# A change to a kernel

A Trainium2 kernel in Tile. Each change is traced through the code before it is run; then its result is given, and at the end why.

## The inputs

From the reference program:

~~~python
D_MODEL = 1024
BATCH = 1
SEQ = 512
DEPTH = 2
HEAD_DIM = 64
A_GROUPS = 4
A_WIDTH = A_GROUPS * HEAD_DIM
A_CHUNK = 128
B_HEADS = 4
B_WIDTH = B_HEADS * HEAD_DIM
RET_CHUNK = 128
ROPE_BASE = 10000.0
C_HEADS = 8
C_KV_HEADS = 2
C_WIDTH = C_HEADS * HEAD_DIM
C_KV_WIDTH = C_KV_HEADS * HEAD_DIM
CMP_BLOCK = 32
CMP_STRIDE = 16
SEL_BLOCK = 64
N_SEL = 8
WINDOW = 512
Q_BLOCK = 128
D_MIX = A_WIDTH + B_WIDTH + C_WIDTH
IN_COLS = 2 * A_WIDTH + 4 * B_WIDTH + C_WIDTH + 6 * C_KV_WIDTH + 3 * C_HEADS
D_FF = 2816
CONV_WIDTH = 3
DN_ALPHA = (2 * DEPTH) ** 0.25
DN_BETA = (8 * DEPTH) ** -0.25
LN_EPS = 1e-5
NEG = -1e30
BIG = 1e30
kernel_name = 'hymba_style_gmlp_retnet_nsa_deepnorm_block'
_first_inputs = setup_inputs
_narrow_inputs = setup_inputs
~~~

The reference program's inputs, by name, type and shape:

~~~text
x: float32 [1, 512, 1024]
c: float32 [1, 1024]
w_ada: float32 [2, 1024, 6144]
b_ada: float32 [2, 6144]
w_in: float32 [2, 1024, 2840]
a_ln_g: float32 [2, 4, 64]
a_ln_b: float32 [2, 4, 64]
a_ws: float32 [2, 4, 128, 128]
a_bs: float32 [2, 4, 128]
b_gn_g: float32 [2, 4, 64]
b_gn_b: float32 [2, 4, 64]
c_pos_k: float32 [2, 32, 64]
c_w1_k: float32 [2, 2048, 64]
c_w2_k: float32 [2, 64, 64]
c_pos_v: float32 [2, 32, 64]
c_w1_v: float32 [2, 2048, 64]
c_w2_v: float32 [2, 64, 64]
w_out: float32 [2, 1024, 1024]
ln1_g: float32 [2, 1024]
ln1_b: float32 [2, 1024]
w_up: float32 [2, 1024, 5632]
conv_w: float32 [2, 3, 5632]
conv_b: float32 [2, 5632]
w_down: float32 [2, 2816, 1024]
ln2_g: float32 [2, 1024]
ln2_b: float32 [2, 1024]
~~~

## The kernel

This version passes the check below. Parts that the changes do not touch are left out, as marked.

~~~python
import math
from contextlib import ExitStack
import numpy as np
import concourse.bass as bass
import concourse.tile as tile
from concourse import mybir
from concourse._compat import with_exitstack
F32 = mybir.dt.float32
F32R = mybir.dt.float32r
BF16 = mybir.dt.bfloat16
AF = mybir.ActivationFunctionType
OP = mybir.AluOpType
AX = mybir.AxisListType
P = 128
S = 512
D = 1024
NT = S // P
KD = D // P
L = 2
HD = 64
IN_COLS = 2840
DFF = 2816
NFF = DFF // P
EPS = 1e-5
ALPHA = (2 * L) ** 0.25
NEG = -1e30
NCMP = 31
PB = 6
C_ZA, C_QB, C_KB, C_VB, C_GB = 0, 512, 768, 1024, 1280
C_QC, C_KCM, C_VCM, C_KSL, C_VSL, C_KWN, C_VWN = 1536, 2048, 2176, 2304, 2432, 2560, 2688
_TABS = [("ident", P), ("cs", NT * 64), ("zx", 8), ("cdec", 2),
         ("m01", 32), ("gmask", P), ("vm", 2), ("cmask", P), ("mcmp", S)]
TAB = {}
# ... lines 34 to 37 left out
NTAB = _o
UNDO = [float(np.exp(-P * np.log1p(-np.exp2(-5.0 - h)))) for h in range(4)]
KTAB = TAB["cmask"][0]
def _tables():
    t = np.zeros((P, NTAB), np.float32)
    def put(name, a):
        a0, a1 = TAB[name]
        t[:, a0:a1] = np.asarray(a, np.float32).reshape(P, a1 - a0)
# ... lines 46 to 70 left out
class Weights:
    AHEAD = 2
    def __init__(self, nc, pool, jobs):
        self.nc, self.pool, self.jobs = nc, pool, jobs
        self.i = 0
        self.raw = {}
        self.parts = {}
        self.slots = {}
    def load(self, i):
        if i >= len(self.jobs) or i in self.raw or i in self.parts:
            return
        t = self.pool.tile([P, 1024], F32, tag="wraw", name="wraw", bufs=3)
        for view, src in self.jobs[i][2]:
            self.nc.sync.dma_start(view(t), src)
        self.raw[i] = t
    def split(self, i):
        if i >= len(self.jobs) or i in self.parts:
            return
        key, n, srcs = self.jobs[i]
# ... lines 90 to 94 left out
        if key in self.slots:
            hi, lo = self.slots[key]()
        else:
            hi = self.pool.tile([P, 1024], F32R, tag="whi", name="whi", bufs=3)
            lo = self.pool.tile([P, 1024], F32R, tag="wlo", name="wlo", bufs=3)
# ... lines 100 to 106 left out
        self.parts[i] = (hi, lo)
    def next(self, key, ahead=AHEAD, loads=3):
        i = self.i
        assert self.jobs[i][0] == key, (self.jobs[i][0], key)
        self.i += 1
        self.split(i)
        r = self.parts.pop(i)
        self.parts[i] = None
        raw = r.__class__ is not tuple
        for j in range(i + 1, i + 1 + ahead):
            if j < len(self.jobs) and self.jobs[j][1] != "raw":
                for j2 in range(i + 1, j):
                    self.load(j2)
                self.split(j)
        for j in range(i + 1, i + 1 + loads - raw):
            self.load(j)
        return r
@with_exitstack
def tile_trunk(ctx, tc, I, tab, out, dbg=None, layers=L):
    nc = tc.nc
    V, A, G, T = nc.vector, nc.scalar, nc.gpsimd, nc.tensor
    const = ctx.enter_context(tc.tile_pool(name="const", bufs=1))
    wpool = ctx.enter_context(tc.tile_pool(name="w", bufs=2))
    pool = ctx.enter_context(tc.tile_pool(name="sb", bufs=1))
    psum = ctx.enter_context(tc.tile_pool(name="ps", bufs=8, space=bass.MemoryType.PSUM))
    def ps():
        return psum.tile([P, 512], F32, tag="ps", name="ps")
    def t2(dt=F32):
        return pool.tile([P, 512], dt, tag="t2", name="t2", bufs=4)
    def m4(name):
        return pool.tile([P, 1024], F32, tag="m4", name=name, bufs=5)
    def big(name, dt=F32):
        return pool.tile([P, 13 * P], dt, tag="big", name=name, bufs=4)
    def pt(dt=F32):
        return pool.tile([P, 512], dt, tag="p", name="pt", bufs=PB)
    def hA(name, dt=F32R):
        return pool.tile([P, 4, 512], dt, tag="hA", name=name, bufs=4)
    def hB(name, dt=F32R):
        return pool.tile([P, 4, 512], dt, tag="hB", name=name, bufs=3)
    def h4(name, dt=F32R):
        return pool.tile([P, 2, 512], dt, tag="h4", name=name, bufs=2)
    def show(name, ap):
        if dbg is not None and name in dbg:
            nc.sync.dma_start(dbg[name], ap)
    def mark(name):
        if dbg is not None and "_mark" in dbg:
            dbg["_mark"](nc, name)
    def sub(o, a, hi):
        V.tensor_tensor(o, a, hi.bitcast(F32), op=OP.subtract)
    jobs = []
    def in_src(l, c0, w):
        return I["w_in"][l].rearrange("(k p) n -> p k n", p=P)[:, :, c0:c0 + w]
    def job_cols(key, l, parts, k0=0, k1=KD):
        tot = sum(w for _, w in parts)
        kk = k1 - k0
        srcs = []
        off = 0
        for c0, w in parts:
            srcs.append((lambda t, off=off, w=w, tot=tot, kk=kk:
                         t[:, :kk * tot].rearrange("p (k n) -> p k n", k=kk)[:, :, off:off + w],
                         in_src(l, c0, w)[:, k0:k1, :]))
            off += w
        jobs.append((key, kk * tot, srcs))
    ADA_RUNS = {0: (0, D), 1: (3 * D, 4 * D), 2: (2 * D, 5 * D)}
    ADA_AT = [n for n in range(4, 60) if n % 8 != 7]
    def ada_jobs(l, bank):
        wa = I["w_ada"][l].rearrange("(p k) n -> p k n", k=KD)
        return [(("ada", l, bank, k, h), "raw", [(lambda t: t[:, :D], wa[:, k, c0:c0 + D])])
                for k in range(KD) for h, c0 in enumerate(ADA_RUNS[bank])] + [None, None]
    def job_tm(key, l, parts):
        for h in range(2):
            job_cols(key + (h,), l, parts, 4 * h, 4 * h + 4)
    def job_rows(key, ap, r0, ncol, c0, nr):
        srcs = [(lambda t: t[:, :nr * ncol].rearrange("p (k n) -> p k n", k=nr),
                 ap[r0:r0 + nr * P, c0:c0 + ncol].rearrange("(k p) n -> p k n", p=P))]
        jobs.append((key, nr * ncol, srcs))
    VGK = ((0, 3), (3, 6), (6, 8))
    for l in range(layers):
# ... lines 185 to 200 left out
        for n in range(32):
            if n % 8 in (0, 2):
                nm, c0 = (("rq", C_QB), ("rk", C_KB), ("rv", C_VB), ("rg", C_GB))[n // 8]
                h = n % 8 // 2
                job_cols((nm, l, h), l, [(c0, 256)], 4 * h, 4 * h + 4)
            if n in ADA_AT and aj:
                j = aj.pop(0)
                if j:
                    jobs.append(j)
        jobs.extend(j for j in aj if j)
        for cc in range(4):
            for h in range(2):
                job_rows(("wo", l, cc, h), I["w_out"][l], 512 * h, 256, cc * 256, 4)
        wu = I["w_up"][l]
        for ct in range(NFF):
            for b in range(2):
                job_rows(("up", l, ct, b), wu, 0, P, b * DFF + ct * P, KD)
        for kk in range(NFF):
            job_rows(("dn", l, kk), I["w_down"][l], kk * P, D, 0, 1)
    ws = Weights(nc, wpool, jobs)
    tb = const.tile([P, KTAB], F32, name="tb")
    nc.sync.dma_start(tb, tab[:, :KTAB])
# ... lines 223 to 225 left out
    def tabv(name):
        a, b = TAB[name]
        return tb[:, a:b]
    ident = tabv("ident")
    cs = tabv("cs").rearrange("p (c s f) -> p c s f", c=NT, s=2)
    identb = const.tile([P, P], BF16, name="identb")
    V.tensor_copy(identb, ident)
    cmaskb = const.tile([P, P], BF16, name="cmaskb")
    V.tensor_copy(cmaskb, tm_)
    mcmpb = const.tile([P, S], BF16, name="mcmpb")
    V.tensor_copy(mcmpb, tm2)
    mhalf = const.tile([P, 16], F32, name="mhalf")
    V.memset(mhalf, -0.5)
    cin = const.tile([P, KD], F32, name="cin")
    nc.sync.dma_start(cin, I["c"].rearrange("b (p k) -> p (b k)", k=KD))
    ce = const.tile([P, KD], F32, name="ce")
    A.activation(ce, cin, AF.Exp, scale=-1.0)
# ... lines 243 to 245 left out
    ones = const.tile([P, 32], F32, name="ones")
    V.memset(ones, 1.0)
    XA = const.tile([P, NT, D], F32, name="xa")
    X = [XA[:, t, :] for t in range(NT)]
    def bcast_row(dst, src):
        nc.sync.dma_start(dst, src[None, :].to_broadcast([P, src.shape[0]]))
    def ada_bank(l, bank):
        pm = ps()
        bt = ada_bias(l, bank)
        for k in range(KD):
            for h in range(2):
                raw = ws.next(("ada", l, bank, k, h))
                for a2 in range(2):
                    a = 2 * h + a2
                    T.matmul(pm[32 * a:32 * a + 32, :], ce[:, k:k + 1].to_broadcast([P, 32]), raw[:, a2 * 512:(a2 + 1) * 512],
                             start=(k == 0), stop=(k == KD - 1), tile_position=(0, 32 * a))
                yield
        yield from ada_finish(l, bank, pm, bt)
    def ada_dve(l, bank):
        accs = []
        bt = ada_bias(l, bank)
        for c0 in ADA_RUNS[bank]:
            acc = m4("acc")
            accs.append(acc)
            for k in range(KD):
                raw = big("araw")[:, :D]
                nc.gpsimd.dma_start(raw, I["w_ada"][l].rearrange("(p k) n -> p k n", k=KD)[:, k, c0:c0 + D])
                if k == 0:
                    V.tensor_scalar(acc, raw, ce[:, 0:1], None, op0=OP.mult)
                else:
                    V.scalar_tensor_tensor(acc, raw, ce[:, k:k + 1], acc, op0=OP.mult, op1=OP.add)
                yield
# ... lines 278 to 283 left out
    def ada_bias(l, bank):
        bt = pool.tile([P, 512], F32, tag="adab", name="adab", bufs=1)
        for a in range(4):
            c0 = ADA_RUNS[bank][a // 2] + 512 * (a % 2)
            nc.gpsimd.dma_start(bt[32 * a:32 * a + 32, :], I["b_ada"][l][None, c0:c0 + 512].to_broadcast([32, 512]))
        return bt
    def ada_finish(l, bank, pm, bt):
        ms = pool.tile([P, 512], F32, tag="modg", name="modg", bufs=1) if bank == 2 else bt
# ... lines 292 to 294 left out
        if bank != 2:
            pc = ps()
            for j in range(4):
                T.transpose(pc[:, j * P:(j + 1) * P], ms[:, j * P:(j + 1) * P], ident)
            res = pool.tile([P, 2, KD], F32, tag="modc", name="modc", bufs=3)
            V.tensor_copy(res.rearrange("p s (a j) -> p (s a) j", j=4),
                          pc.rearrange("p (j s x) -> p s j x", j=4, s=4)[:, :, :, 0])
            V.tensor_scalar(res[:, 1, :], res[:, 1, :], 1.0, None, op0=OP.add)
        ada_out[l, bank] = res
        yield
    ada_out = {}
    UP_HALVES = 1
    IN_HALVES = 2
    LAST = 4
    def ada_ahead(l):
        for bank in range(3):
            yield from ada_dve(l, bank)
    def run(g):
        for _ in g:
            pass
    def params(l):
        rows = t2()[:68, :P]
        for j, nm in enumerate(("ln1_g", "ln1_b", "ln2_g", "ln2_b")):
            nc.sync.dma_start(rows[8 * j:8 * j + 8, :], I[nm][l].rearrange("(k p) -> k p", p=P))
        for j, nm in enumerate(("c_pos_k", "c_pos_v")):
            nc.sync.dma_start(rows[32 + 16 * j:48 + 16 * j, :],
                              I[nm][l].rearrange("(m a) d -> m (a d)", a=2))
        nc.sync.dma_start(rows[64:68, :], I["a_bs"][l])
        cw = t2()[:44, :].rearrange("k (w p) -> k w p", w=4)
        nc.sync.dma_start(cw[:, 0:3, :], I["conv_w"][l].rearrange("w (k p) -> k w p", p=P))
        nc.sync.dma_start(cw[:, 3, :], I["conv_b"][l].rearrange("(k p) -> k p", p=P))
        pp = ps()
        T.transpose(pp[:, 0:68], rows, ident[:68, :68])
        for j in range(4):
            T.transpose(pp[:, 68 + 44 * j:112 + 44 * j], cw[:, j, :], ident[:44, :44])
        cols = pool.tile([P, 244], F32, tag="pcol", name="pcol", bufs=2)
        V.tensor_copy(cols, pp[:, :244])
        return dict(ln1g=cols[:, 0:8], ln1b=cols[:, 8:16], ln2g=cols[:, 16:24], ln2b=cols[:, 24:32],
                    pos=[cols[:, 32:48], cols[:, 48:64]], bs=cols[:, 64:68],
                    cw=cols[:, 68:244].rearrange("p (w k) -> p w k", w=4))
    def affine(mc, g=None, b=None):
        ab = pool.tile([P, 2, KD], F32, tag="ab", name="ab", bufs=1)
        if g is None:
            V.tensor_copy(ab[:, 0, :], mc[:, 1, :])
            V.tensor_copy(ab[:, 1, :], mc[:, 0, :])
        else:
            V.tensor_tensor(ab[:, 0, :], mc[:, 1, :], g, op=OP.mult)
            V.tensor_tensor(ab[:, 1, :], mc[:, 1, :], b, op=OP.mult)
            V.tensor_tensor(ab[:, 1, :], ab[:, 1, :], mc[:, 0, :], op=OP.add)
        return ab
    def to_h(t, src, ab, hh, hl):
        for q in range(2):
            pb = ps()
            for j in range(4):
                c = 4 * q + j
                T.transpose(pb[:, j * P:(j + 1) * P], src[:, c * P:(c + 1) * P], ident)
            h32 = t2()
            for j in range(4):
                c = 4 * q + j
                o, i = h32[:, j * P:(j + 1) * P], pb[:, j * P:(j + 1) * P]
                if j % 2:
                    A.activation(o, i, AF.Identity, bias=ab[:, 1, c:c + 1], scale=ab[:, 0, c:c + 1])
                else:
                    V.tensor_scalar(o, i, ab[:, 0, c:c + 1], ab[:, 1, c:c + 1], op0=OP.mult, op1=OP.add)
            A.copy(hh[q][:, :, t * P:(t + 1) * P], h32.rearrange("p (j n) -> p j n", j=4))
            parts = hl[q] if isinstance(hl[q], tuple) else (hl[q],)
            w = 4 // len(parts)
            for j, part in enumerate(parts):
                sub(part[:, :, t * P:(t + 1) * P],
                    h32.rearrange("p (j n) -> p j n", j=4)[:, w * j:w * j + w],
                    hh[q][:, w * j:w * j + w, t * P:(t + 1) * P])
    def mm3(o, lh, ll, rh, rl, first, last):
        T.matmul(o, lh, rh, start=first, stop=False)
        T.matmul(o, lh, rl, start=False, stop=False)
        T.matmul(o, ll, rh, start=False, stop=last)
    def hpart(h, k):
        t = h[k // 4]
        if isinstance(t, tuple):
            return t[k % 4 // 2][:, k % 2, :]
        return t[:, k % 4, :]
    def norm64(x, gt, bt_):
        xg = x.rearrange("p (n d) -> p n d", d=HD)
        ng = 8
        st = pool.tile([P, 4, ng], F32, tag="nst", name="nst", bufs=2)
        V.reduce_sum(st[:, 0, :], xg, axis=AX.X)
        V.tensor_scalar(st[:, 1, :], st[:, 0, :], -1.0 / HD, None, op0=OP.mult)
        V.tensor_tensor(xg, xg, st[:, 1, :, None].to_broadcast([P, ng, HD]), op=OP.add)
        sq = t2()
        A.activation(sq, x, AF.Square)
        V.reduce_sum(st[:, 2, :], sq.rearrange("p (n d) -> p n d", d=HD), axis=AX.X)
        V.tensor_scalar(st[:, 2, :], st[:, 2, :], 1.0 / HD, EPS, op0=OP.mult, op1=OP.add)
        G.tensor_tensor(st[:, 3, :], st[:, 2, :], mhalf[:, :ng], op=OP.pow)
        V.tensor_tensor(xg, xg, st[:, 3, :, None].to_broadcast([P, ng, HD]), op=OP.mult)
        xn = x.rearrange("p (n f) -> p n f", f=256)
        V.tensor_tensor(xn, xn, gt[:, None, :].to_broadcast([P, 2, 256]), op=OP.mult)
        V.tensor_tensor(xn, xn, bt_[:, None, :].to_broadcast([P, 2, 256]), op=OP.add)
    def compress_load(l):
        w1 = []
        for nm in ("c_w1_k", "c_w1_v"):
            w = big("w1")[:, :1024].rearrange("p (m e) -> p m e", m=16)
            nc.sync.dma_start(w, I[nm][l].rearrange("(m p) e -> p m e", p=P))
            w1.append(w)
        w2 = pool.tile([64, 2, P], F32, tag="cw2", name="cw2", bufs=1)
        nc.sync.dma_start(w2[:, 0, 0:64], I["c_w2_k"][l])
        nc.sync.dma_start(w2[:, 0, 64:128], I["c_w2_k"][l])
        nc.sync.dma_start(w2[:, 1, 0:64], I["c_w2_v"][l])
        return w1, w2
    def compress_in(pk, pos):
        F = big("F")[:, :1024].rearrange("p (h g n m) -> p h g n m", h=2, g=2, n=32)
        for h in range(2):
            for g in range(2):
                for a in range(2):
                    src = pk[64 * g:64 * g + 64, :].rearrange("p (n m a) -> p a n m", n=32, a=2)[:, a]
                    V.tensor_tensor(F[64 * a:64 * a + 64, h, g], src,
                                    pos[64 * a:64 * a + 64, None, 8 * h:8 * h + 8].to_broadcast([64, 32, 8]),
                                    op=OP.add)
        return F
    def compress_mm(F, w1):
        pc = ps()
        for m in range(16):
            h = m // 8
            T.matmul(pc[:64, :62], w1[:, m, :], F[:, h, :, h:h + 31, m % 8], start=(m == 0), stop=(m == 15))
        return pc
    for l in range(layers):
        mark(f"{l}ada")
        if l == 0:
            hh = [hA("hh0"), hA("hh1")]
            hl = [hA("hl0"), hA("hl1")]
        else:
            hh, hl = nxt_h
        def fm(key, o, halves=False):
            wh, wl = ws.next(key)
            for n0, n1 in (((0, 256), (256, 512)) if halves else ((0, 512),)):
                for k in range(KD):
                    c = slice(k * P, (k + 1) * P)
                    mm3(o[:, n0:n1], wh[:, c], wl[:, c], hpart(hh, k)[:, n0:n1], hpart(hl, k)[:, n0:n1],
                        k == 0 and n0 == 0, k == KD - 1 and n1 == 512)
        def tm(wt, o, t, n, k0, k1, first, last):
            wh, wl = [w[:, :(k1 - k0) * n].rearrange("p (k n) -> p k n", n=n) for w in wt]
            for k in range(k0, k1):
                sl = slice(t * P, (t + 1) * P)
                a, b = hpart(hh, k)[:, sl], hpart(hl, k)[:, sl]
                T.matmul(o, a, wh[:, k - k0, :], start=(first and k == 0), stop=False)
                T.matmul(o, a, wl[:, k - k0, :], start=False, stop=False)
                T.matmul(o, b, wh[:, k - k0, :], start=False, stop=(last and k == KD - 1))
        def tm_all(key, done):
            wts = []
            for tp in range(2):
                bank = ps()
                for h in range(2):
                    if not tp:
                        wts.append(ws.next(key + (h,)))
                    for s_ in range(2):
                        tm(wts[h], bank[:, s_ * 256:(s_ + 1) * 256], 2 * tp + s_, 256, 4 * h, 4 * h + 4,
                           s_ == 0, s_ == 1)
                        if h and s_:
                            done(tp, bank)
                        yield
        mark(f"{l}in")
        Q = [hB("q0"), hB("q1")] if l else None
        def put_q(r, pq):
            qa, qb = Q[0][:, r, :], Q[1][:, r, :]
            A.activation(qa[0:64], pq[0:64], AF.Copy, scale=HD ** -0.5)
            A.activation(qb[64:128], pq[64:128], AF.Copy, scale=HD ** -0.5)
            V.scalar_tensor_tensor(qa[64:128], pq[0:64], HD ** -0.5, qa[0:64].bitcast(F32),
                                   op0=OP.mult, op1=OP.subtract)
            V.scalar_tensor_tensor(qb[0:64], pq[64:128], HD ** -0.5, qb[64:128].bitcast(F32),
                                   op0=OP.mult, op1=OP.subtract)
        cmp_ps = []
        if l:
            par = params(l)
            w1, w2 = compress_load(l)
            for j, nm in enumerate(("kc", "vc")):
                pk = ps()
                fm((nm, l), pk, j < IN_HALVES)
                cmp_ps.append(compress_in(pk, par["pos"][j]))
            for r in range(4):
                pq = ps()
                fm(("q", l, r), pq)
                put_q(r, pq)
        else:
            ab = pool.tile([P, 2, KD], F32, tag="ab", name="ab", bufs=1)
            wa = I["w_ada"][0].rearrange("(p k) n -> p k n", k=KD)
            xv = I["x"][0].rearrange("(t p) d -> p t d", p=P)
            banks = [ps() for _ in range(6)]
            raws = {}
            def start_load(k):
                if k >= KD:
                    return
                c = slice(k * P, (k + 1) * P)
                nc.sync.dma_start(XA[:, :, c], xv[:, :, c])
                r = hB("a0", F32).rearrange("p a n -> p (a n)").rearrange("p (k s n) -> p k s n", k=KD, s=2)
                for s_ in range(2):
                    nc.sync.dma_start(r[:, :, s_, :], wa[:, :, s_ * D + k * P:s_ * D + (k + 1) * P])
                raws[k] = r
                ws.load(k)
            start_load(0)
            rows16 = t2()[:16, :P]
# ... lines 493 to 495 left out
            bcol = pool.tile([P, 16], F32, tag="bcol", name="bcol", bufs=1)
            V.tensor_copy(bcol, pb[:, 0:16])
            start_load(1)
            def start_h(k):
                r = raws.pop(k)
                acc = pt()[:, :256].rearrange("p (s n) -> p s n", s=2)
                for k2 in range(KD):
                    if k2 == 0:
                        V.tensor_scalar(acc, r[:, 0], ce[:, 0:1], None, op0=OP.mult)
                    else:
                        V.scalar_tensor_tensor(acc, r[:, k2], ce[:, k2:k2 + 1], acc, op0=OP.mult, op1=OP.add)
                pc = ps()
                for s_ in range(2):
                    T.matmul(pc[:, s_:s_ + 1], acc[:, s_, :], ones[:, 0:1], start=True, stop=True)
                V.tensor_scalar(ab[:, 1, k:k + 1], pc[:, 0:1], bcol[:, k:k + 1], None, op0=OP.add)
                V.tensor_scalar(ab[:, 0, k:k + 1], pc[:, 1:2], bcol[:, 8 + k:9 + k], 1.0, op0=OP.add, op1=OP.add)
                pb = ps()
                for t in range(NT):
                    T.transpose(pb[:, t * P:(t + 1) * P], XA[:, t, k * P:(k + 1) * P], ident)
                h32 = t2()
                A.activation(h32, pb, AF.Identity, bias=ab[:, 1, k:k + 1], scale=ab[:, 0, k:k + 1])
                A.copy(hpart(hh, k), h32)
                sub(hpart(hl, k), h32, hpart(hh, k))
            start_h(0)
            for k in range(KD):
                start_load(k + 2)
                if k + 1 < KD:
                    start_h(k + 1)
                wh, wl = ws.next(("s", k), 0, 0)
                for j in range(6):
                    c = slice(j * P, (j + 1) * P)
                    mm3(banks[j], wh[:, c], wl[:, c], hpart(hh, k), hpart(hl, k), k == 0, k == KD - 1)
            for t in range(NT):
                G.tensor_scalar(X[t], X[t], ALPHA, None, op0=OP.mult)
            par = params(l)
            w1, w2 = compress_load(l)
            for j in range(2):
                cmp_ps.append(compress_in(banks[4 + j], par["pos"][j]))
            Q = [hB("q0"), hB("q1")]
            for r in range(4):
                put_q(r, banks[r])
        PC, CS = [], []
        def cmp_scores(kc):
            for g in range(2):
                pc = ps()
                for r in range(4):
                    T.matmul(pc[32 * r:32 * r + 32, :], kc[:, g * 32:(g + 1) * 32], Q[g][:, r, :].bitcast(F32),
                             start=True, stop=True, tile_position=(0, 32 * r))
                CS.append(pool.tile([P, 512], F32, tag="yc", name="cs", bufs=2))
                V.tensor_tensor(CS[g], pc, mcmpb, op=OP.add)
        def cmp_softmax(tp):
# ... lines 547 to 554 left out
            sm = pool.tile([P, 3, 16], F32, tag="csm", name="csm", bufs=2)
# ... lines 556 to 568 left out
        def cmp_transpose(tp, p):
            if not PC:
                PC.extend(pool.tile([P, 512], F32, tag="pcT", name="pcT", bufs=2) for _ in range(2))
            pT = ps()
            for ii in range(2):
                for g in range(2):
                    T.transpose(pT[:, (2 * g + ii) * P:(2 * g + ii + 1) * P],
                                p[:, (2 * ii + g) * P:(2 * ii + g + 1) * P], ident)
            for g in range(2):
                A.copy(PC[g][:, tp * 256:(tp + 1) * 256], pT[:, g * 256:(g + 1) * 256])
        U, Vv = m4("U"), m4("Vv")
        for j, (nm, dst) in enumerate((("za0", U), ("za1", Vv))):
            run(tm_all((nm, l), lambda tp, pz, dst=dst: A.activation(
                dst[:, tp * 512:(tp + 1) * 512], pz, AF.Gelu_apprx_tanh)))
            if j == 0:
                hid = t2()[:64, :256].rearrange("p (g r n) -> p g r n", g=2, r=4)
                hk = pool.tile([64, 2, 32], F32, tag="hk", name="hk", bufs=1)
# ... lines 586 to 598 left out
                kc = pool.tile([P, 64], F32, tag="kc", name="kc", bufs=1)
                A.copy(kc, pc[:, 0:64])
                vcs = pool.tile([P, 2, 2, HD], F32, tag="vcs", name="vcs", bufs=1)
# ... lines 602 to 607 left out
        VS = h4("vs", F32).rearrange("p b (t n) -> p b t n", t=NT)
        gates = pool.tile([P, NT, 24], F32, tag="gates", name="gates", bufs=1)
# ... lines 610 to 620 left out
        def gmlp():
            al = pool.tile([P, 2, 256], F32, tag="al", name="al", bufs=1)
# ... lines 623 to 645 left out
        KH = hB("kh")
        KL = h4("kl")
# ... lines 648 to 664 left out
        RB = {}
        def retention():
            bl = pool.tile([P, 2, 256], F32, tag="al", name="bl", bufs=1)
            bcast_row(bl[:, 0, :], I["b_gn_g"][l].rearrange("g d -> (g d)"))
            bcast_row(bl[:, 1, :], I["b_gn_b"][l].rearrange("g d -> (g d)"))
            R = [m4("rot").rearrange("p (c n) -> p c n", c=NT) for _ in range(2)]
# ... lines 671 to 688 left out
                def put(tp, pz, j=j):
                    for s in range(2):
                        rotate(pz[:, s * 256:(s + 1) * 256], R[j][:, 2 * tp + s, :], 2 * tp + s,
                               zx[:, 4 * j:4 * j + 4])
# ... lines 693 to 695 left out
            def put_g(tp, pz):
                d = gb[:, tp * 512:(tp + 1) * 512]
                A.activation(d, pz, AF.Exp, scale=-1.0)
                V.tensor_scalar(d, d, 1.0, None, op0=OP.add)
                V.reciprocal(d, d)
                V.tensor_tensor(d, d, pz, op=OP.mult)
# ... lines 702 to 704 left out
            st = pool.tile([P, 4, HD], F32, tag="state", name="state", bufs=1)
# ... lines 706 to 761 left out
        YC = {}
        def scores(hp, b, i):
# ... lines 764 to 776 left out
            sm = pool.tile([P, 3, 2], F32, tag="sm", name="sm", bufs=4)
# ... lines 778 to 791 left out
        def transposes(i, pp, PT):
            for e in range(2):
                pb = ps()
                for j in range(i + 1):
                    T.transpose(pb[:, j * P:(j + 1) * P], pp[e][:, j * P:(j + 1) * P], ident)
                A.copy(PT[e][:, i:i + 3 * i + 1:3, :], pb[:, :(i + 1) * P].rearrange("p (j q) -> p j q", q=P))
        def pv_mm(hp, b, PT, po):
# ... lines 799 to 810 left out
            YC[hp] = pool.tile([P, 512], F32, tag="yc", name="yc", bufs=2)
            A.copy(YC[hp], po)
        def attention():
            units = [(hp, b, i) for hp in range(4) for b in range(2) for i in range(NT)]
            LOOK = 2
            pend = {}
            PT = po = None
            for u, (hp, b, i) in enumerate(units):
# ... lines 819 to 821 left out
                if i == 0:
                    PT = [big("pT").rearrange("p (a q) -> p a q", q=P) for _ in range(2)]
# ... lines 824 to 833 left out
        def filler():
            ada = (x for bank in (1, 2) for x in ada_bank(l, bank)) if l == 0 else iter(())
            for n, ev in enumerate(retention()):
                yield ev
                if n in ADA_AT:
                    next(ada, None)
            yield from ada
        yh = yl = None
        def put_y(c, src):
            q, j = divmod(c, 4)
            A.copy(yh[q][:, j, :], src)
            sub(yl[q][:, j, :], src, yh[q][:, j, :])
        fg = filler()
        mark(f"{l}att")
        ypend = []
        for ev in attention():
            if ev is not None:
                ypend.append(ev[1])
            mark(f"{l}fill")
            ev2 = next(fg, None)
            mark(f"{l}att")
            if ev2 == "projected":
                yh = [hA("yh0"), hA("yh1")]
                yl = [hA("yl0"), hA("yl1")]
            if yh is not None:
                for m in ypend:
                    put_y(4 + m, YC[m])
# ... lines 861 to 864 left out
        for m in ypend:
            put_y(4 + m, YC[m])
        for j, src in enumerate((U, RB["yb"])):
            s3 = src.rearrange("p (c f) -> p c f", c=NT)
            for f in range(2):
# ... lines 870 to 872 left out
                put_y(2 * j + f, pb)
        show(f"ya{l}", U)
        show(f"yb{l}", RB["yb"])
        show(f"yc{l}", yh[1].bitcast(F32))
        def rows(l, goff, gname, bname, scale):
            gr = m4("grow")
            for a in range(2):
                G.partition_broadcast(gr[:, a * 512:(a + 1) * 512],
                                      ada_out[l, 2][32 * (goff + a):32 * (goff + a) + 1, :], channels=P)
            lg_, lb_ = m4("lg"), m4("lb")
            bcast_row(lg_, I[gname][l])
            bcast_row(lb_, I[bname][l])
            if scale != 1.0:
                for r in (lg_, lb_):
                    tc.keep_in_program_order(G.tensor_scalar(r, r, scale, None, op0=OP.mult))
            return gr, lg_, lb_
        def gains(t, lgr, lbr):
            tc.keep_in_program_order(G.tensor_tensor(X[t], X[t], lgr, op=OP.mult))
            G.tensor_tensor(X[t], X[t], lbr, op=OP.add)
        def resid(t, c0, n, o, gr, eng):
            tmp = t2()[:, :n]
            V.tensor_tensor(tmp, o, gr[:, c0:c0 + n], op=OP.mult)
            eng.tensor_tensor(X[t][:, c0:c0 + n], X[t][:, c0:c0 + n], tmp, op=OP.add)
        def stats(t, st, nst):
            mv = pool.tile([P, 4], F32, tag="mv", name="mv", bufs=4)
            V.bn_aggr(mv[:, 0:2], st[:, :nst, :])
            G.tensor_scalar(mv[:, 2:3], mv[:, 1:2], EPS, None, op0=OP.add)
            G.tensor_tensor(mv[:, 3:4], mv[:, 2:3], mhalf[:, 0:1], op=OP.pow)
            return mv
        def normalize(t, mv):
            V.tensor_scalar(X[t], X[t], mv[:, 0:1], mv[:, 3:4], op0=OP.subtract, op1=OP.mult)
        mark(f"{l}wout")
        gr, lgr, lbr = rows(l, 0, "ln1_g", "ln1_b", ALPHA)
        ab = affine(ada_out[l, 1], par["ln1g"], par["ln1b"])
        h2h = [hB("h2h0"), hB("h2h1")]
        h2l = [hB("h2l0"), (h4("h2l1"), h4("h2l2"))]
        bst = [pool.tile([P, 4, 6], F32, tag="bst", name="bst", bufs=4) for _ in range(NT)]
        def pair_slots(*tags):
            tg = iter(tags)
            shape = {"big": ([P, 13 * P], 4), "m4": ([P, 1024], 5)}
            def one():
                t = next(tg)
                return pool.tile(shape[t][0], F32R, tag=t, name="wx", bufs=shape[t][1])[:, :1024]
            return lambda: (one(), one())
        ws.slots[("wo", l, 2, 1)] = pair_slots("big", "big")
        ws.slots[("wo", l, 3, 0)] = pair_slots("big", "big")
        ws.slots[("wo", l, 3, 1)] = pair_slots("m4", "m4")
        wo = {}
        def wo_mm(cc, t, po):
            sl = slice(t * P, (t + 1) * P)
            for k in range(8):
                wh, wl = wo[cc, k // 4]
                mm3(po, hpart(yh, k)[:, sl], hpart(yl, k)[:, sl], wh[:, k % 4, :], wl[:, k % 4, :], k == 0, k == 7)
        def wo_get(cc, hf, ahead=Weights.AHEAD):
            wo[cc, hf] = [w.rearrange("p (k n) -> p k n", k=4) for w in ws.next(("wo", l, cc, hf), ahead)]
        for cc in range(2):
            for hf in range(2):
                wo_get(cc, hf)
            for t in range(NT):
                po = ps()[:, :256]
                wo_mm(cc, t, po)
                resid(t, cc * 256, 256, po, gr, V if t == NT - 1 else G)
                V.bn_stats(bst[t][:, cc, :], X[t][:, cc * 256:(cc + 1) * 256])
        for cc in range(2, 4):
            for hf in range(2):
                wo_get(cc, hf, 0 if cc == 3 and hf else Weights.AHEAD)
        for t in range(NT):
            for cc in range(2, 4):
                po = ps()[:, :256]
                wo_mm(cc, t, po)
                resid(t, cc * 256, 256, po, gr, V if t == NT - 1 else G)
                V.bn_stats(bst[t][:, cc, :], X[t][:, cc * 256:(cc + 1) * 256])
            normalize(t, stats(t, bst[t], 4))
            if t:
                to_h(t - 1, X[t - 1], ab, h2h, h2l)
        to_h(NT - 1, X[NT - 1], ab, h2h, h2l)
        for t in range(NT):
            gains(t, lgr, lbr)
            show(f"x1_{l}_{t}", X[t])
        mark(f"{l}up")
        gr, lgr, lbr = rows(l, 2, "ln2_g", "ln2_b", ALPHA if l + 1 < layers else 1.0)
        GT = [hA(f"g{q}", F32) for q in range(4)]
        def gsl(ct):
            if ct < 16:
                return GT[ct // 4][:, ct % 4, :]
            return GX[(ct - 16) // 3][:, (ct - 16) % 3, :]
        GX = []
        cwc = par["cw"]
        ahead = ada_ahead(l + 1) if l + 1 < layers else iter(())
        for ct in range(NFF):
            if ct == 16:
                GX.extend([big("gx")[:, :1536].rearrange("p (a n) -> p a n", a=3) for _ in range(2)])
            ts_ = []
            wts, pas = [], []
            for b in range(2):
                wts.append(ws.next(("up", l, ct, b)))
                pas.append(ps())
            for n0, n1 in (((0, 256), (256, 512)) if ct < UP_HALVES else ((0, 512),)):
                for b in range(2):
                    for k in range(KD):
                        c = slice(k * P, (k + 1) * P)
                        wh, wl = wts[b][0][:, c], wts[b][1][:, c]
                        mm3(pas[b][:, n0:n1], wh, wl, hpart(h2h, k)[:, n0:n1], hpart(h2l, k)[:, n0:n1],
                            k == 0 and n0 == 0, k == KD - 1 and n1 == 512)
            for b in range(2):
                pa = pas[b]
                a = t2()
                cx = b * NFF + ct
                A.activation(a, pa, AF.Identity, bias=cwc[:, 3, cx:cx + 1], scale=cwc[:, 2, cx:cx + 1])
                V.scalar_tensor_tensor(a[:, 1:], pa[:, :-1], cwc[:, 1, cx:cx + 1], a[:, 1:], op0=OP.mult, op1=OP.add)
                V.scalar_tensor_tensor(a[:, 2:], pa[:, :-2], cwc[:, 0, cx:cx + 1], a[:, 2:], op0=OP.mult, op1=OP.add)
                ts_.append(a)
            A.activation(ts_[0], ts_[0], AF.Silu)
            V.tensor_tensor(gsl(ct), ts_[0], ts_[1], op=OP.mult)
            for _ in range(3):
                next(ahead, None)
        run(ahead)
        mark(f"{l}down")
        pd = [[ps() for _ in range(2)] for _ in range(NT)]
        if l + 1 < layers:
            ab = affine(ada_out[l + 1, 0], par["ln2g"], par["ln2b"])
            nxt_h = ([hA("hh0"), hA("hh1")], [hA("hl0"), hA("hl1")])
        bst = [pool.tile([P, 4, 6], F32, tag="bst", name="bst", bufs=4) for _ in range(NT)]
        for ct in range(NFF - LAST, NFF):
            def slot(last=ct == NFF - 1):
                if last:
                    return [h4("wx").rearrange("p a n -> p (a n)") for _ in range(2)]
                t = hB("wx").rearrange("p (h a) n -> p h (a n)", h=2)
                return t[:, 0, :], t[:, 1, :]
            ws.slots["dn", l, ct] = slot
        gtail = []
        def gsplit(ct):
            if ct <= NFF - LAST:
                gh, gl = pt(F32R), pt(F32R)
            else:
                if not gtail:
                    gtail.extend(big("gt", F32R)[:, :1536].rearrange("p (a n) -> p a n", a=3) for _ in range(2))
                gh, gl = [g[:, ct - (NFF - LAST) - 1, :] for g in gtail]
            A.copy(gh, gsl(ct))
            sub(gl, gsl(ct), gh)
            return gh, gl
        gs = {0: gsplit(0)}
        def down(t, half, ct, gp, wt):
            sl = slice(t * P, (t + 1) * P)
            wh, wl = [w[:, half * 512:(half + 1) * 512] for w in wt]
            mm3(pd[t][half], gp[0][:, sl], gp[1][:, sl], wh, wl, ct == 0, ct == NFF - 1)
        for ct in range(NFF - LAST):
            wt = ws.next(("dn", l, ct))
            gs[ct + 1] = gsplit(ct + 1)
            gp = gs.pop(ct)
            for t in range(NT):
                for half in range(2):
                    down(t, half, ct, gp, wt)
        mark(f"{l}dlast")
        wts = {}
        for ct in range(NFF - LAST, NFF):
            wts[ct] = ws.next(("dn", l, ct))
            if ct + 1 < NFF:
                gs[ct + 1] = gsplit(ct + 1)
        def finish(t, mv):
            if l + 1 < layers:
                to_h(t, X[t], ab, *nxt_h)
        for t in range(NT):
            for half in range(2):
                for ct in range(NFF - LAST, NFF):
                    down(t, half, ct, gs[ct], wts[ct])
            for half in range(2):
                resid(t, half * 512, 512, pd[t][half], gr, V if t == NT - 1 else G)
                V.bn_stats(bst[t][:, half, :], X[t][:, half * 512:(half + 1) * 512])
            mv = stats(t, bst[t], 2)
            if l + 1 < layers:
                normalize(t, mv)
                if t:
                    finish(t - 1, None)
            else:
                V.scalar_tensor_tensor(X[t], X[t], mv[:, 0:1], lgr, op0=OP.subtract, op1=OP.mult)
                V.scalar_tensor_tensor(X[t], X[t], mv[:, 3:4], lbr, op0=OP.mult, op1=OP.add)
                nc.sync.dma_start(out[0, t * P:(t + 1) * P, :], X[t])
        if l + 1 < layers:
            finish(NT - 1, None)
            for t in range(NT):
                gains(t, lgr, lbr)
_INS = ['x', 'c', 'w_ada', 'b_ada', 'w_in', 'a_ln_g', 'a_ln_b', 'a_ws', 'a_bs', 'b_gn_g', 'b_gn_b',
        'c_pos_k', 'c_w1_k', 'c_w2_k', 'c_pos_v', 'c_w1_v', 'c_w2_v', 'w_out', 'ln1_g', 'ln1_b',
        'w_up', 'conv_w', 'conv_b', 'w_down', 'ln2_g', 'ln2_b']
_OUTS = [((1, S, D), 'float32')]
def kernel(**inputs):
    import concourse.bacc as _bacc
    from concourse.bass_utils import run_bass_kernel_spmd as _run
    nc = _bacc.Bacc("TRN2", target_bir_lowering=False, num_devices=1)
    arrays, ins = {}, {}
    for name in _INS:
        a = np.ascontiguousarray(inputs[name])
        arrays[f"in_{name}_dram"] = a
        ins[name] = nc.dram_tensor(f"in_{name}_dram", a.shape, mybir.dt.from_np(a.dtype), kind="ExternalInput").ap()
    tabs = _tables()
    arrays["in_tables_dram"] = tabs
    tab = nc.dram_tensor("in_tables_dram", tabs.shape, F32, kind="ExternalInput").ap()
    shape, dtype = _OUTS[0]
    out = nc.dram_tensor("out_0_dram", shape, mybir.dt.from_np(np.dtype(dtype)), kind="ExternalOutput").ap()
# ... lines 1073 to 1077 left out
~~~

## The check

Each version is built for the chip and then run in the instruction-level simulator with its race detector on. The run must end, and the outputs must be finite and agree with the reference within bounds. A version can fail by a data race, a semaphore race, a deadlock, NaN or inf, wrong values, a read of memory that it has not written, or a refusal by the build. The simulator fills memory that was never written with NaN and refuses most reads of bytes that still belong to an earlier tile. Tile gives a tile its slot at its first write; tiles of one tag take their slots in the order in which the code first writes them, while other ready work may be reordered; a deadlock over slots is found when the kernel is built.

## Change 1, to the kernel above

~~~diff
--- before.py
+++ after.py
@@ -303,8 +303,7 @@
         ada_out[l, bank] = res
         yield
     ada_out = {}
-    UP_HALVES = 1
-    IN_HALVES = 2
+    IN_HALVES = 4
     LAST = 4
     def ada_ahead(l):
         for bank in range(3):
@@ -356,13 +355,13 @@
                     A.activation(o, i, AF.Identity, bias=ab[:, 1, c:c + 1], scale=ab[:, 0, c:c + 1])
                 else:
                     V.tensor_scalar(o, i, ab[:, 0, c:c + 1], ab[:, 1, c:c + 1], op0=OP.mult, op1=OP.add)
-            A.copy(hh[q][:, :, t * P:(t + 1) * P], h32.rearrange("p (j n) -> p j n", j=4))
+            hi = hh[q].rearrange("p j n -> p (j n)")[:, t * 512:(t + 1) * 512]
+            A.copy(hi, h32)
             parts = hl[q] if isinstance(hl[q], tuple) else (hl[q],)
-            w = 4 // len(parts)
+            w = 512 // len(parts)
             for j, part in enumerate(parts):
-                sub(part[:, :, t * P:(t + 1) * P],
-                    h32.rearrange("p (j n) -> p j n", j=4)[:, w * j:w * j + w],
-                    hh[q][:, w * j:w * j + w, t * P:(t + 1) * P])
+                sub(part.rearrange("p j n -> p (j n)")[:, t * w:(t + 1) * w], h32[:, w * j:w * (j + 1)],
+                    hi[:, w * j:w * (j + 1)])
     def mm3(o, lh, ll, rh, rl, first, last):
         T.matmul(o, lh, rh, start=first, stop=False)
         T.matmul(o, lh, rl, start=False, stop=False)
@@ -372,6 +371,12 @@
         if isinstance(t, tuple):
             return t[k % 4 // 2][:, k % 2, :]
         return t[:, k % 4, :]
+    def htok(h, k, t0, t1):
+        t, j = h[k // 4], k % 4
+        if isinstance(t, tuple):
+            t, j = t[j // 2], j % 2
+        v = t.rearrange("p j n -> p (j n)").rearrange("p (t j n) -> p t j n", t=NT, n=P)
+        return v[:, t0, j, :] if t1 == t0 + 1 else v[:, t0:t1, j, :]
     def norm64(x, gt, bt_):
         xg = x.rearrange("p (n d) -> p n d", d=HD)
         ng = 8
@@ -422,18 +427,21 @@
             hl = [hA("hl0"), hA("hl1")]
         else:
             hh, hl = nxt_h
-        def fm(key, o, halves=False):
-            wh, wl = ws.next(key)
-            for n0, n1 in (((0, 256), (256, 512)) if halves else ((0, 512),)):
-                for k in range(KD):
-                    c = slice(k * P, (k + 1) * P)
-                    mm3(o[:, n0:n1], wh[:, c], wl[:, c], hpart(hh, k)[:, n0:n1], hpart(hl, k)[:, n0:n1],
-                        k == 0 and n0 == 0, k == KD - 1 and n1 == 512)
+        def hx(h, k, t0, t1):
+            return htok(h, k, t0, t1) if l else hpart(h, k)[:, t0 * P:t1 * P]
+        def fm(key, o, part=None, wt=None):
+            wt = wt or ws.next(key)
+            n0, n1 = (0, 512) if part is None else (256 * part, 256 * part + 256)
+            for k in range(KD):
+                c = slice(k * P, (k + 1) * P)
+                oo = o[:, n0:n1].rearrange("p (t n) -> p t n", n=P) if l else o[:, n0:n1]
+                mm3(oo, wt[0][:, c], wt[1][:, c], hx(hh, k, n0 // P, n1 // P), hx(hl, k, n0 // P, n1 // P),
+                    k == 0 and n0 == 0, k == KD - 1 and n1 == 512)
+            return wt
         def tm(wt, o, t, n, k0, k1, first, last):
             wh, wl = [w[:, :(k1 - k0) * n].rearrange("p (k n) -> p k n", n=n) for w in wt]
             for k in range(k0, k1):
-                sl = slice(t * P, (t + 1) * P)
-                a, b = hpart(hh, k)[:, sl], hpart(hl, k)[:, sl]
+                a, b = hx(hh, k, t, t + 1), hx(hl, k, t, t + 1)
                 T.matmul(o, a, wh[:, k - k0, :], start=(first and k == 0), stop=False)
                 T.matmul(o, a, wl[:, k - k0, :], start=False, stop=False)
                 T.matmul(o, b, wh[:, k - k0, :], start=False, stop=(last and k == KD - 1))
@@ -462,16 +470,27 @@
                                    op0=OP.mult, op1=OP.subtract)
         cmp_ps = []
         if l:
-            par = params(l)
+            par = next_par
+            keys = [("kc", l), ("vc", l)] + [("q", l, r) for r in range(4)]
+            banks, wts = [], []
+            for j in range(IN_HALVES):
+                if j == 2:
+                    last_h()
+                banks.append(ps())
+                wts.append(fm(keys[j], banks[j], 0))
+            if IN_HALVES <= 2:
+                last_h()
             w1, w2 = compress_load(l)
-            for j, nm in enumerate(("kc", "vc")):
-                pk = ps()
-                fm((nm, l), pk, j < IN_HALVES)
-                cmp_ps.append(compress_in(pk, par["pos"][j]))
-            for r in range(4):
-                pq = ps()
-                fm(("q", l, r), pq)
-                put_q(r, pq)
+            for j in range(6):
+                if j < IN_HALVES:
+                    fm(keys[j], banks[j], 1, wts[j])
+                else:
+                    banks.append(ps())
+                    fm(keys[j], banks[j])
+                if j < 2:
+                    cmp_ps.append(compress_in(banks[j], par["pos"][j]))
+                else:
+                    put_q(j - 2, banks[j])
         else:
             ab = pool.tile([P, 2, KD], F32, tag="ab", name="ab", bufs=1)
             wa = I["w_ada"][0].rearrange("(p k) n -> p k n", k=KD)
@@ -935,7 +954,7 @@
                 V.bn_stats(bst[t][:, cc, :], X[t][:, cc * 256:(cc + 1) * 256])
         for cc in range(2, 4):
             for hf in range(2):
-                wo_get(cc, hf, 0 if cc == 3 and hf else Weights.AHEAD)
+                wo_get(cc, hf)
         for t in range(NT):
             for cc in range(2, 4):
                 po = ps()[:, :256]
@@ -945,12 +964,9 @@
             normalize(t, stats(t, bst[t], 4))
             if t:
                 to_h(t - 1, X[t - 1], ab, h2h, h2l)
-        to_h(NT - 1, X[NT - 1], ab, h2h, h2l)
-        for t in range(NT):
-            gains(t, lgr, lbr)
-            show(f"x1_{l}_{t}", X[t])
+        ws.slots["up", l, 1, 1] = pair_slots("m4", "m4")
+        n_up = (lgr, lbr)
         mark(f"{l}up")
-        gr, lgr, lbr = rows(l, 2, "ln2_g", "ln2_b", ALPHA if l + 1 < layers else 1.0)
         GT = [hA(f"g{q}", F32) for q in range(4)]
         def gsl(ct):
             if ct < 16:
@@ -959,21 +975,32 @@
         GX = []
         cwc = par["cw"]
         ahead = ada_ahead(l + 1) if l + 1 < layers else iter(())
+        def up_mm(ct, part=None, got=None):
+            wts, pas = got or ([], [])
+            n0, n1 = (0, 512) if part is None else (256 * part, 256 * part + 256)
+            for b in range(2):
+                if not got:
+                    wts.append(ws.next(("up", l, ct, b)))
+                    pas.append(ps())
+                for k in range(KD):
+                    c = slice(k * P, (k + 1) * P)
+                    mm3(pas[b][:, n0:n1].rearrange("p (t n) -> p t n", n=P), wts[b][0][:, c], wts[b][1][:, c],
+                        htok(h2h, k, n0 // P, n1 // P), htok(h2l, k, n0 // P, n1 // P),
+                        k == 0 and n0 == 0, k == KD - 1 and n1 == 512)
+            return pas if part is None else (wts, pas)
+        first = [up_mm(0, 0)]
+        to_h(NT - 1, X[NT - 1], ab, h2h, h2l)
+        first.append(up_mm(1, 0))
+        up_ps = {ct: up_mm(ct, 1, first[ct])[1] for ct in range(2)}
+        for t in range(NT):
+            gains(t, *n_up)
+            show(f"x1_{l}_{t}", X[t])
+        gr, lgr, lbr = rows(l, 2, "ln2_g", "ln2_b", ALPHA if l + 1 < layers else 1.0)
         for ct in range(NFF):
             if ct == 16:
                 GX.extend([big("gx")[:, :1536].rearrange("p (a n) -> p a n", a=3) for _ in range(2)])
             ts_ = []
-            wts, pas = [], []
-            for b in range(2):
-                wts.append(ws.next(("up", l, ct, b)))
-                pas.append(ps())
-            for n0, n1 in (((0, 256), (256, 512)) if ct < UP_HALVES else ((0, 512),)):
-                for b in range(2):
-                    for k in range(KD):
-                        c = slice(k * P, (k + 1) * P)
-                        wh, wl = wts[b][0][:, c], wts[b][1][:, c]
-                        mm3(pas[b][:, n0:n1], wh, wl, hpart(h2h, k)[:, n0:n1], hpart(h2l, k)[:, n0:n1],
-                            k == 0 and n0 == 0, k == KD - 1 and n1 == 512)
+            pas = up_ps.pop(ct) if ct in up_ps else up_mm(ct)
             for b in range(2):
                 pa = pas[b]
                 a = t2()
@@ -987,6 +1014,8 @@
             for _ in range(3):
                 next(ahead, None)
         run(ahead)
+        if l + 1 < layers:
+            next_par = params(l + 1)
         mark(f"{l}down")
         pd = [[ps() for _ in range(2)] for _ in range(NT)]
         if l + 1 < layers:
@@ -1049,9 +1078,10 @@
                 V.scalar_tensor_tensor(X[t], X[t], mv[:, 3:4], lbr, op0=OP.mult, op1=OP.add)
                 nc.sync.dma_start(out[0, t * P:(t + 1) * P, :], X[t])
         if l + 1 < layers:
-            finish(NT - 1, None)
-            for t in range(NT):
-                gains(t, lgr, lbr)
+            def last_h(done=finish, gains=gains, lgr=lgr, lbr=lbr):
+                done(NT - 1, None)
+                for t in range(NT):
+                    gains(t, lgr, lbr)
 _INS = ['x', 'c', 'w_ada', 'b_ada', 'w_in', 'a_ln_g', 'a_ln_b', 'a_ws', 'a_bs', 'b_gn_g', 'b_gn_b',
         'c_pos_k', 'c_w1_k', 'c_w2_k', 'c_pos_v', 'c_w1_v', 'c_w2_v', 'w_out', 'ln1_g', 'ln1_b',
         'w_up', 'conv_w', 'conv_b', 'w_down', 'ln2_g', 'ln2_b']
~~~

### Trace

1. Hunks in order.
   - `UP_HALVES` goes and `IN_HALVES` becomes 4.
   - `to_h` writes `hh` and `hl` token-major, with `t * 512` offsets (`t * w` in each part).
   - `htok` is new and reads that layout.
   - `fm` takes `part` and `wt`. `hx` picks the layout by layer, and `tm` uses it.
   - Layer 1's entry takes `par = next_par`, runs four first halves, and calls `last_h()` at `j == 2` (tags `ps`, `whi`, `wlo`, `hA`).
   - `wo_get` uses `AHEAD` 2 throughout.
   - `to_h(NT - 1, ...)`, `gains` and `rows(l, 2, ...)` move behind the first up matmuls. Job `("up", l, 1, 1)` goes to two `m4` slots.
   - `up_mm` replaces the inline up matmuls.
   - `params(l + 1)` moves before down.
   - The tail of layer l becomes the closure `last_h`, run in the next layer.

2. Layout of a full tile. For t=0 `to_h` writes flat elements 0:512, for t=3 it writes 1536:2048, and inside each the order is (j, n). `htok` views `(t j n)` with t=4, n=128, so j=4, and `v[:, 3, j, :]` starts at 1536+128j. For the pair `h2l1`/`h2l2`, w=256 and t=3 writes 768:1024. `htok` gets j=2 there, and `t[j // 2], j % 2` matches parts 0 and 1. The source slices `h32[:, w*j:w*(j+1)]` cover features 0-1 and 2-3. The two sides agree.

3. Do layer 0 and `yh` still read their own layout? Layer 0 writes through `A.copy(hpart(hh, k), h32)`, and `hx` takes `hpart` when l is 0. `put_y` writes `yh[q][:, j, :]` and `wo_mm` reads it with `hpart`. Both are unchanged.

4. Operands. With part 0 the moving operand is `v[:, 0:2, j, :]`, shape [128,2,128], and the output view is [128,2,128]. With no part it is 4x128=512 fp32, one bank. Partitions come from dim 0 and later dims step within the row, as the Trainium skill's SBUF page requires. `tm` takes one t, so the stationary operand is a plain [128,128].

5. Accumulation by halves. `start` is true at k=0, n0=0 only. It clears the bank's bits, and the second half finds its columns' bits clear and overwrites at its first product. Between the halves of `pas[0]`, other starts go to other banks. The PSUM page's rule for two groups with disjoint columns fits.

6. Slots for the up weights. Jobs wo(2,1) and wo(3,0) sit in `big` and wo(3,1) in `m4`, so `whi` holds wo(1,0), wo(1,1), wo(2,0). The longer lookahead at wo(3,1) splits up(0,0) and up(0,1) into the first two once their matmuls end. up(1,0) follows wo(2,0), and up(1,1) goes to `m4`. The split of up(2,0) is coded before the second half of up 0, and it needs up(0,0)'s slot. Does that block? `up_mm(0, 1, ...)` needs only `to_h(NT - 1)` and held weights, and it makes no first write on `whi`. It may run first and free the slot.

7. `m4` has 5 slots: gr, lg, lb and the two of wo(3,1). The two for up(1,1) follow wo(3,1)'s release. Then `rows(l, 2)` needs three: gr is free after the last `resid`, lg and lb after the moved `gains`. The order is consistent. PSUM at this point holds four up banks plus transient `to_h` banks, inside 8.

8. Layer 1's entry holds kc, vc, q0 and q1 for part 1, against `whi` bufs=3. q1's split waits for kc's second half, coded later. That half writes bank 0, already first written, and needs no new slot, so it may be reordered ahead. No cycle follows from the printed lines.

9. `params(1)` before down takes the second `pcol` (bufs=2). `par` still names layer 0's during `affine(ada_out[l + 1, 0], par["ln2g"], ...)`, and layer 1 rebinds it from `next_par`. Its two `t2` tiles and one bank are released by the transposes and the copy. This closes.

10. Now `last_h`. It is `def last_h(done=finish, gains=gains, lgr=lgr, lbr=lbr)`, with body `done(NT - 1, None)`. The defaults freeze the function objects and the rows. Do the names inside those functions stay valid? `gains` reads `X` and its arguments, which do not change. `finish` is untouched by the diff:
    `def finish(t, mv):` / `if l + 1 < layers:` / `to_h(t, X[t], ab, *nxt_h)`.
    Here `l` is the loop variable of `for l in range(layers)` in `tile_trunk`, a free variable of `finish` read at the call.

11. By hand with layers=2. In l=0 the down loop calls `finish(0)`, `finish(1)`, `finish(2)` at t=1, 2, 3, with l=0, so 1<2 and `to_h` writes elements 0:1536 of `hh0`, `hh1`, `hl0`, `hl1`. `last_h` is only defined there. The loop advances to l=1. At `j == 2`, `last_h()` calls `finish(3, None)`, the test is 1+1<2, false, and nothing is issued. `ab` and `nxt_h` would still name the right objects, as layer 1's rebinding of `ab` comes only in wout, but the call to `to_h` is never reached. `gains` then runs normally.

12. Does anything else write block 3? `hh, hl = nxt_h` names the same `hA` tiles. No printed line between that and the fm calls writes them. Elements 1536:2048 of all four tiles have no writer under these names.

13. First reader. `fm(keys[j], banks[j], 0)` reads t 0:2, which is written. Then `fm(keys[0], banks[0], 1, wts[0])` reads `htok(hh, 0, 2, 4)`, whose second block is `hh0` 1536:1664. The `hA` slots (bufs=4) last held `g0` to `g3`, fully written in the up phase by `gsl(ct)`. The read therefore meets bytes that still belong to an earlier tile, in kc's second-half matmuls, on every schedule.

14. Weighing. The layout, the halved accumulation and the slot orders close on the printed lines. The late read of `l` in `finish` is certain and independent of timing. The wrong tokens would also give wrong values, but the refused read comes before any output is compared. A slot cycle at the build remains only a small possibility, from the four held input weights. The forecast is a read of another tile's data in layer 1's input projection.

Verdict before the run: it reads memory that it has not written, or goes out of bounds (chance of passing: 3 in 100).

### Result

The version read memory that it had not written, or went out of bounds.

~~~text
RuntimeError: Attempt to read data for sbuf tensor hh0_5602 (id: 661) accessed memory that's potentially conflicting with
  - g0_3643 (line 143, id: 410)
~~~

## Trying a fix

Steps 10 to 13 found it: `hh0_5602` (id 661) is layer 1's `hh0`, whose unwritten block still belongs to `g0_3643` (line 143, id 410). `finish` must issue `to_h` whatever `l` has become; every caller already tests the layer, so its own test can go.

~~~diff
--- before.py
+++ after.py
@@ -1060,6 +1060,5 @@
                 gs[ct + 1] = gsplit(ct + 1)
         def finish(t, mv):
-            if l + 1 < layers:
-                to_h(t, X[t], ab, *nxt_h)
+            to_h(t, X[t], ab, *nxt_h)
         for t in range(NT):
             for half in range(2):
~~~

The deferred call now writes elements 1536:2048 of all four tiles before the second halves read them; `ab` and `nxt_h` still name layer 0's results there. The last layer never calls `finish`. New demand is two `ps` banks beside two held ones and two `t2` tiles, which fit. The split of q1 now waits through kc's second half for this `to_h`, without a cycle. Left-out readers of the token-major tiles remain the main risk. Chance of passing: 88 in 100.

The patched version passed the check.

The run confirms that the block is now written and nothing it hid fails; it was not run on a chip. The patch cures the fault: `to_h` for t = 3 is issued, and the late call stays deferred, so no part of the change is given up. One clause of the forecast is false. "The last layer never calls `finish`": layer 1 calls layer 0's `finish` through `last_h()`; only its own goes uncalled. No other printed deferred call reads `l`.

## Why change 1 failed

The deciding rule is Python's late binding, seen in the code: `finish` reads `l` from `tile_trunk` when it is called, not when it is defined. Before change 1, `finish(NT - 1, None)` ran inside layer 0, and that timing protected the same lines.

A chip would be harmed too (not run): the instructions are missing from the program, so layer 1 would project stale gated values as tokens 384 to 511.

The trace in hindsight. The forecast was right, and by the true cause. Steps 10 and 11 decided it, and steps 12 and 13 followed the hole to the refused read. One clause of step 6 is false: `up(0,0)` is split already at `wo(3,0)`, whose lookahead is 2 in both versions, so the longer lookahead at `wo(3,1)` adds only the split of `up(0,1)`. The slots that step 6 derives stay the same.

The patched version's pass settles the doubts of steps 6, 7 and 8 for this check: the orders of the `whi` and `m4` slots, with four input weights needed for second halves against `bufs=3`, build and run. Step 8 rested partly on Tile's freedom to move ready matmuls ahead, and kc's second half now also waits for the late `to_h`. The pass also supports steps 2 to 5 on the token-major layout and the halved accumulation in the simulator.

To carry over. When a call made inside a loop body is deferred into a closure that runs in a later trip or after the loop, list every free variable of the closure and of the functions it calls, guards included, and evaluate each at the new call time. Freezing the function object as a default argument does not freeze the loop index that it reads.
